# A change to a kernel

A Trainium2 kernel in Tile. Each change is traced through the code before it is run; then its result is given, and at the end why.

## The inputs

From the reference program:

~~~python
D_MODEL = 1024
BATCH = 1
SEQ = 2048
DEPTH = 1
CTX_LEN = 256
GRID_W = 64
ATT_HEADS = 8
ATT_KV_HEADS = 2
ATT_GROUP = ATT_HEADS // ATT_KV_HEADS
ATT_HEAD_DIM = 64
ATT_WIDTH = ATT_HEADS * ATT_HEAD_DIM
ATT_KV_WIDTH = ATT_KV_HEADS * ATT_HEAD_DIM
AXIS_DIM = ATT_HEAD_DIM // 2
ROPE_THETA = 10000.0
Q_BLOCK = 128
HG_HEADS = 4
HG_HEAD_DIM = 128
HG_WIDTH = HG_HEADS * HG_HEAD_DIM
MIX_WIDTH = ATT_WIDTH + HG_WIDTH
CHUNK = 64
D_FF = ((8 * D_MODEL // 3 + 255) // 256) * 256
EPS = 1e-6
IN_SIZES = (ATT_WIDTH, ATT_KV_WIDTH, ATT_KV_WIDTH, HG_WIDTH, HG_WIDTH, HG_WIDTH, HG_WIDTH, HG_WIDTH)
IN_COLS = sum(IN_SIZES)
IN_SPLIT_IDX = tuple(int(v) for v in np.cumsum(IN_SIZES)[:-1])
kernel_name = "hymba_gqa_hgrn2_prefix_dit_block"
_drawn_inputs = setup_inputs
def setup_inputs(seed: int = 0) -> dict:
    key = jax.random.key(seed)
    ks = jax.random.split(key, 17)
    nrm = lambda k, shape, s: jax.random.normal(k, shape, jnp.float32) * s
    return {
        "x": nrm(ks[0], (BATCH, SEQ, D_MODEL), 1.0),
        "c": nrm(ks[1], (BATCH, D_MODEL), 1.0),
        "ctx": nrm(ks[2], (BATCH, CTX_LEN, D_MODEL), 1.0),
        "c_ctx": nrm(ks[3], (D_MODEL,), 1.0),
        "w_mod": nrm(ks[4], (DEPTH, D_MODEL, 6 * D_MODEL), 0.5 * D_MODEL ** -0.5),
        "b_mod": nrm(ks[5], (DEPTH, 6 * D_MODEL), 0.02),
        "g_norm1": 1.0 + nrm(ks[6], (DEPTH, D_MODEL), 0.02),
        "w_in": nrm(ks[7], (DEPTH, D_MODEL, IN_COLS), D_MODEL ** -0.5),
        "g_q": 1.0 + nrm(ks[8], (DEPTH, ATT_HEAD_DIM), 0.02),
        "g_k": 1.0 + nrm(ks[9], (DEPTH, ATT_HEAD_DIM), 0.02),
        "lb_raw": nrm(ks[10], (DEPTH + 1, 2, HG_WIDTH), 0.5),
        "g_hg": 1.0 + nrm(ks[11], (DEPTH, HG_HEAD_DIM), 0.02),
        "w_out": nrm(ks[12], (DEPTH, MIX_WIDTH, D_MODEL), MIX_WIDTH ** -0.5),
        "g_norm2": 1.0 + nrm(ks[13], (DEPTH, D_MODEL), 0.02),
        "w_gu": nrm(ks[14], (DEPTH, D_MODEL, 2 * D_FF), D_MODEL ** -0.5),
        "w_down": nrm(ks[15], (DEPTH, D_FF, D_MODEL), D_FF ** -0.5),
        "g_final": 1.0 + nrm(ks[16], (D_MODEL,), 0.02),
    }
def setup_inputs(seed=0):
    import zlib
    import numpy as np
    out = dict(_drawn_inputs(seed))
    spreads = {}
    factors = {'ctx': 8.0,
     'c_ctx': 7.014,
     'g_norm1': 8.0,
     'g_q': 8.0,
     'g_k': 8.0,
     'lb_raw': 8.0,
     'g_hg': 8.0,
     'g_norm2': 8.0,
     'g_final': 2.861}
    for name, (base, spread) in spreads.items():
        noise = np.random.default_rng([zlib.crc32(name.encode()), seed]).standard_normal(out[name].shape)
        drawn = base * np.exp(spread * noise) if base else spread * noise
        out[name] = __import__('jax').numpy.asarray(drawn.astype(out[name].dtype))
    for name, factor in factors.items():
        out[name] = (out[name] * factor).astype(out[name].dtype)
    return out
~~~

## The kernel

This version passes the check below. Parts that the changes do not touch are left out, as marked.

~~~python
from contextlib import ExitStack
import numpy as np
import concourse.bass as bass
import concourse.tile as tile
from concourse import mybir
from concourse._compat import with_exitstack
F32 = mybir.dt.float32
F32R = mybir.dt.float32r
I32 = mybir.dt.int32
AF = mybir.ActivationFunctionType
ALU = mybir.AluOpType
AX = mybir.AxisListType
P = 128
D = 1024
KT = D // P
T = 2048
NC_TOK = 256
NTOK = T + NC_TOK
DFF = 2816
NFF = DFF // P
# ... lines 21 to 27 left out
SP = 1
# ... lines 29 to 41 left out
LEFT = ("A11", "A12", "A22", "S1", "S2", "S3", "S4")
RIGHT = ("T1", "T2", "T3", "T4")
# ... lines 44 to 53 left out
def block_kernel(ctx: ExitStack, tc: tile.TileContext, a: dict, out: bass.AP, dbg=None):
    nc = tc.nc
    PSUM = bass.MemoryType.PSUM
    f32v = lambda t: t.bitcast(F32)
    def pool(stack, name, bufs=1, space=None, side=None):
        kw = dict(name=name, bufs=bufs, reuse_waits="tile", side=side)
        if space is not None:
            kw["space"] = space
        return stack.enter_context(tc.tile_pool(**kw))
# ... lines 63 to 79 left out
    NHF = NFF // 2
    s_hid = [{n: dram(f"s_hid{j}{n}", [NHF, P, 512]) for n in LEFT} for j in range(2)]
    s_wt = {n: dram(f"s_w{n}", [NHF, P, 512]) for n in RIGHT}
# ... lines 83 to 105 left out
    def columns(sp, ps, name, srcs, dst, tag="rw"):
        n = sum(v.shape[0] for v in srcs)
        rw = sp.tile([P, 512], F32, tag=tag, name=f"rw_{name}", **({"bufs": QE} if tag == "qe" else {}))[:32, :P]
# ... lines 109 to 112 left out
        pt = ps.tile([P, 512], F32, tag="t", name=f"pt_{name}")
        nc.tensor.transpose(pt[:, :n], rw[:n], ident[:n, :n])
        nc.vector.tensor_copy(dst, pt[:, :n])
    with ExitStack() as st:
# ... lines 117 to 126 left out
        columns(sm, ps_t, "b", [a["b_mod"][0, :2 * D].rearrange("(k p) -> k p", p=P)], bcol)
# ... lines 128 to 160 left out
        lr = sm.tile([P, 2, 8], F32, name="lr", bufs=1)
        columns(sm, ps_t, "lb", [a["lb_raw"][l].rearrange("d (h p) -> (d h) p", p=P) for l in range(2)],
                lr.rearrange("p a k -> p (a k)"))
        lm = sm.tile([P, 8], F32, name="lm", bufs=1)
        nc.vector.tensor_tensor(lm, lr[:, 0, :], lr[:, 1, :], op=ALU.max)
        for l in range(2):
            nc.vector.tensor_tensor(lr[:, l, :], lr[:, l, :], lm, op=ALU.subtract)
        nc.scalar.activation(lr, lr, AF.Exp)
        nc.vector.tensor_tensor(lm, lr[:, 0, :], lr[:, 1, :], op=ALU.add)
        nc.vector.reciprocal(lm, lm)
        for l in range(2):
            nc.vector.tensor_tensor(lbc[:, l, :], lr[:, l, :], lm, op=ALU.mult)
    with ExitStack() as st:
        pool(st, "rowpad", side="right").tile([P, 96], F32, name="rowpad")
        wst_p = pool(st, "wst", 1, side="right")
        w_pools = [pool(st, "wA", 1), pool(st, "wB", 1, side="right")]
# ... lines 177 to 183 left out
        xp = ExitStack()
        xpp = pool(xp, "xp", 4, side="right")
        xp2 = pool(xp, "xp2", 1, side="right")
        ps_mm = pool(st, "ps_mm", 4, PSUM)
        nchunk = [0]
        def load_w(pieces):
# ... lines 190 to 193 left out
            for c0, n in pieces:
                nc.sync.dma_start(ws[:, :, o:o + n],
                                  a["w_in"][0, :, c0:c0 + n].rearrange("(k p) c -> p k c", p=P))
# ... lines 197 to 210 left out
        with ExitStack() as p1:
            ps_x = pool(p1, "ps_x", 4, PSUM)
            xh = pool(p1, "xh", 2)
            for gr in list(range(1, NTOK // 256)) + [0]:
                if gr == 0:
                    xp.close()
                    hTc = pool(st, "hTc", side="right")
                    hT[0] = [hTc.tile([P, KT, 256], F32R, name=f"hT{w}0") for w in "hl"]
                    xp2 = pool(p1, "xp3", 2, side="right")
# ... lines 220 to 223 left out
                for j in range(2):
                    xt = (xpp if gr else xp2).tile([P, D], F32, tag="xt", name=f"xt{gr}_{j}")
                    nc.sync.dma_start(xt, src[j * P:(j + 1) * P, :])
                    if gr:
                        jk = xp2.tile([P, D], F32, tag="jk", name=f"jk{gr}_{j}")
# ... lines 229 to 232 left out
                    rs = rstd_from(sm, ss, D, 1, f"x{gr}_{j}")
# ... lines 234 to 240 left out
                for kk in range(KT // 2):
                    pt = ps_x.tile([P, 512], F32, tag="t", name=f"xT{gr}_{kk}")
                    for i in range(2):
                        for j, xt in enumerate(xs):
                            k = 2 * kk + i
                            nc.tensor.transpose(pt[:, i * 256 + j * P:i * 256 + (j + 1) * P],
                                                xt[:, k * P:(k + 1) * P], ident)
                    hh = xh.tile([P, 512], F32, tag="h", name=f"h{gr}_{kk}")
                    for i in range(2):
                        k = 2 * kk + i
                        cs = slice(i * 256, (i + 1) * 256)
                        if kk == 1:
                            nc.scalar.activation(hh[:, cs], pt[:, cs], AF.Identity,
                                                 scale=modc[:, mo, k:k + 1], bias=modc[:, mo + 1, k:k + 1])
                        else:
                            nc.vector.tensor_scalar(hh[:, cs], pt[:, cs], modc[:, mo, k:k + 1],
# ... lines 257 to 262 left out
        evF = pool(st, "evF", 1, side="right")
        qp = pool(st, "qp", 1, side="right")
# ... lines 265 to 291 left out
        def mm_cols(pm, w, b, c0):
            n = sizes[b]
            for k in range(KT):
                for i, (wi, hi) in enumerate(((0, 0), (0, 1), (1, 0))):
                    nc.tensor.matmul(pm[:, :n], w[wi][:, k, c0:c0 + P], hT[b][hi][:, k, :],
                                     start=(k == 0 and i == 0), stop=(k == KT - 1 and i == 2))
        def mm_rows(pm, w, b, j):
            for k in range(KT):
                for i, (wi, hi) in enumerate(((0, 0), (1, 0), (0, 1))):
# ... lines 301 to 313 left out
        def jobs_f(h, w):
            t0 = 0
            for b, n in enumerate(sizes):
# ... lines 317 to 328 left out
        def tiles_of(ctx_too):
            t = 0
            for b, n in enumerate(sizes):
# ... lines 332 to 371 left out
        def qk_side(t, c):
# ... lines 373 to 409 left out
            if isq:
# ... lines 411 to 415 left out
                pt = ps_q.tile([P, 512], F32R, tag="pq", name=f"p{name}")
                for i in range(4):
                    half, pr = i // 2, i % 2
                    o = (1 - half) * n + pr * P
                    nc.tensor.transpose(pt[:, i * P:(i + 1) * P], sk[:, o:o + P], identr)
                nc.scalar.activation(sk, f32v(pt), AF.Copy)
# ... lines 422 to 425 left out
            else:
# ... lines 427 to 432 left out
                pt = ps_q.tile([P, 512], F32R, tag="pq", name=f"p{name}")
                for g in range(2):
                    nc.tensor.transpose(pt[:, g * P:(g + 1) * P], sk[:, g].rearrange("p a d -> p (a d)"),
                                        identr)
                nc.scalar.activation(sf[:, :256], f32v(pt[:, :256]), AF.Copy)
# ... lines 438 to 440 left out
        def first_maxima():
            k0, kq = (w_pools[(len(steps) - 2) % 2].tile([P, KT, 256], F32R, tag=t, name=f"early{t}")
# ... lines 443 to 474 left out
        side = []
# ... lines 476 to 478 left out
        def pump(n):
            if mqueue and next(mqueue[0], 0) == 0:
                mqueue.pop(0)
            since[0] += 1
            if side and len(active) < n and since[0] >= SP:
                active.append(side.pop(0))
                since[0] = 0
            for gen in list(active):
                if next(gen, 0) == 0:
                    active.remove(gen)
        ones_of = lambda c0: [(c0, 256)]
        steps = [None, None,
# ... lines 491 to 493 left out
        steps += [(jobs_f, h, [(C_FF + h * P, P), (C_FB + h * P, P)]) for h in range(NH)]
        steps += [(jobs_i, c, ones_of(C_I + c * 256)) for c in range(2)]
        mods = list(range(8, 24))
        kv, hq = jobs_kv(0, first[0]), jobs_hq(0, first[1])
        for b in range(4):
            for gen, n in ((kv, 4 if b < 3 else 6), (hq, 2)):
                if b == 3 and gen is hq:
                    next(kv, 0)
                    w = load_w(steps[2][2])
                for _ in range(n):
                    next(gen)
        next(hq, 0)
        side += [qk_side(t, None) for t in range(NTOK // P)]
        order = ExitStack()
        order.enter_context(tc.manual_schedule(engines={mybir.EngineType.PE}))
        for i in range(2, len(steps)):
            f, c, _ = steps[i]
            wn = None
            if i in (3, 4):
                side += [qk_side(t + 2, c0) for t in range(NCH) for c0 in (i - 3,)]
# ... lines 514 to 516 left out
            if i == len(steps) - 2:
# ... lines 518 to 522 left out
            if i == len(steps) - 1:
                early = first_maxima()
            for n, _ in enumerate(f(c, w)):
                if i == len(steps) - 1 and n > 2:
                    next(early, 0)
                if n == 1 and i + 1 < len(steps):
                    wn = load_w(steps[i + 1][2])
# ... lines 530 to 534 left out
        while side or active or mqueue:
            pump(PUMP)
        order.close()
    with ExitStack() as st:
        kvp = pool(st, "kvp", 1, side="right")
        qpl = pool(st, "qpl", 1, side="right")
        sm = pool(st, "sma", 3, side="right")
        pp = pool(st, "pp", 6, side="right")
        op = pool(st, "op", 1, side="right")
        ps_st = pool(st, "ps_st", 3, PSUM, side="right")
        ps_av = pool(st, "ps_av", 1, PSUM, side="right")
        hst = ExitStack()
# ... lines 547 to 554 left out
        class Unit:
# ... lines 556 to 562 left out
            def load(self):
                h, u, n = self.h, self.u, self.n
                self.F = up.tile([P, 512, 2], F32, tag="F", name=f"F{h}{u}", bufs=1)
                nc.sync.dma_start(self.F[:, :n, :].rearrange("p t d -> p (t d)"),
                                  s_f[h][:, self.t0 * 2:(self.t0 + n) * 2])
                if u:
                    self.q = up.tile([P, 512], F32, tag="q", name=f"q{h}{u}", bufs=1)
                    nc.sync.dma_start(self.q, s_hq[h][:, (u - 1) * 512:u * 512])
            def prepare(self):
                h, u, n, F = self.h, self.u, self.n, self.F
                M = up.tile([P, 512], F32, tag="M", name=f"M{h}{u}_0", bufs=4)
                C = up.tile([P, 512], F32, tag="C", name=f"C{h}{u}_0", bufs=4)
                pair = "p (j s) -> p j s"
                nc.scalar.activation(M[:, :n].rearrange(pair, s=2), strided(F[:], 0, [[4, n // 2], [3, 2]]),
                                     AF.Identity, scale=-1.0, bias=1.0)
                nc.scalar.activation(C[:, :n].rearrange(pair, s=2), strided(F[:], 1, [[4, n // 2], [1, 2]]),
                                     AF.Identity, scale=-1.0, bias=1.0)
                self.M, self.C, self.T = M, C, F
                if u:
                    self.A = kp.tile([P, 512], F32, tag="A", name=f"A{h}{u}", bufs=6)
                    self.Q = kp.tile([P, 2, 512], F32, tag="Q", name=f"Q{h}{u}", bufs=6)
                    self.kk = up.tile([P, 512], F32, tag="o", name=f"kk{h}{u}", bufs=2)
                    nc.gpsimd.tensor_tensor(self.kk, M, C, op=ALU.add)
                    for d in range(2):
                        getattr(nc, QI).tensor_tensor(self.Q[:, 1 - d, :], self.q, F[:, :, d], op=ALU.mult)
            def diagonal(self):
# ... lines 589 to 592 left out
                nc.scalar.activation(self.A, pa, AF.Copy)
# ... lines 594 to 604 left out
            def level(self, pa=None):
                h, u, n, lv, M, C, Tt = self.h, self.u, self.n, self.lv, self.M, self.C, self.T
                hs = 1 << lv
                nb = n // hs
                if u:
                    nc.vector.copy_predicated(
                        self.A.rearrange("p (c i t) -> p c i t", i=2, t=64),
# ... lines 612 to 614 left out
                C2 = up.tile([P, 512], F32, tag="C", name=f"C{h}{u}_{lv + 1}", bufs=4)
                g4 = nb // 4
                odim = [[4 * hs, g4], [3 * hs, 2], [1, hs]]
                if nb >= 4:
# ... lines 619 to 624 left out
                    nc.scalar.activation(strided(M2[:], hs, cdim), strided(C[:], hs, cdim), AF.Copy)
                    nc.scalar.activation(strided(C2[:], 0, odim), strided(C[:], 0, odim), AF.Copy)
                if u:
                    Q4 = self.Q.rearrange("p d (j s h) -> p d j s h", s=2, h=hs)
                    T3 = Tt[:, :nb, :].rearrange("p (j s) d -> p j s d", s=2)
                    sh = [P, nb // 2, hs]
                    nc.gpsimd.tensor_tensor(Q4[:, 1, :, 1, :], Q4[:, 1, :, 1, :],
                                            T3[:, :, 0, 0][:, :, None].to_broadcast(sh), op=ALU.mult)
                    nc.gpsimd.tensor_tensor(Q4[:, 0, :, 0, :], Q4[:, 0, :, 0, :],
                                            T3[:, :, 1, 1][:, :, None].to_broadcast(sh), op=ALU.mult)
                T2 = up.tile([P, nb // 2, 2], F32, tag=f"T{lv}", name=f"T{h}{u}_{lv}",
                             bufs=8 if lv == 6 else 2)
                nc.vector.tensor_reduce(T2, Tt[:, :nb, :].rearrange("p (j s) d -> p j d s", s=2),
                                        axis=AX.X, op=ALU.mult)
                self.M, self.C, self.T = M2, C2, T2
                self.lv += 1
            def keys(self, d):
                h, u = self.h, self.u
                pk = ps_h.tile([P, 512], F32, tag="h", name=f"pk{h}{u}{d}")
                for c in range(self.nch):
                    src = (self.M, self.C)[(c + d) % 2]
# ... lines 646 to 668 left out
        class Readout:
# ... lines 670 to 686 left out
            def output(self, u):
                h, A, Q = self.h, self.units[u].A, self.units[u].Q
                po = self.po = ps_h.tile([P, 512], F32, tag="h", name=f"po{h}{u}")
                for c in range(3, -1, -1):
                    g = (u - 1) * 4 + c
                    cs = slice(c * P, (c + 1) * P)
                    nc.tensor.matmul(po[:, cs], A[:, cs], self.V[:, g + 2, :], start=True, stop=False)
                    nc.tensor.matmul(po[:, cs], Q[:, 1, cs], self.S[:, g + 2, :], start=False, stop=False)
                    nc.tensor.matmul(po[:, cs], Q[:, 0, cs], self.states.pop(g), start=False, stop=True)
# ... lines 696 to 710 left out
        class Recurrence:
            def __init__(self):
                self.lanes, self.made, self.ctx = {}, {}, {}
                self.V, self.S, self.heads = {}, {}, {}
                self.starts = {1 + 7 * (n // 2) + 3 * (n % 2): n for n in range(4 * NH)}
                self.beside, self.late = iter(()), None
                self.plan = {}
                for n in range(4 * NH):
                    r, h = 8 + 7 * (n // 2) + 3 * (n % 2), n // 4
                    self.at(r, 0, self.close, n, 0)
                    self.at(r, 1, self.close, n, 1)
# ... lines 722 to 728 left out
                    else:
                        self.at(r, 2, self.forward, n)
                        self.at(r, 4, self.readout, h)
                        steps = [(self.chain, 4), (self.output, 4), (self.chain, 3), (self.output, 3),
# ... lines 733 to 735 left out
                        for (f, u), (d, j) in zip(steps, places):
                            self.at(r + d, j, f, h, u)
            def at(self, r, j, f, *args):
                assert (r, j) not in self.plan
                self.plan[r, j] = f, args
# ... lines 741 to 744 left out
            def context(self, h):
                c = self.ctx[h] = Unit(h, 0)
                c.load()
# ... lines 748 to 753 left out
            def close(self, n, d):
                self.made[n].keys(d)
# ... lines 756 to 760 left out
            def forward(self, n):
                self.made[n].forward(self.V[n // 4], self.S[n // 4])
            def readout(self, h):
                self.heads[h] = Readout(h, self.V[h], self.S[h],
                                        {u: self.made[4 * h + u - 1] for u in range(1, 5)}, self.ctx[h])
# ... lines 766 to 771 left out
            def begin(self, r):
                n = self.starts.get(r)
                if n is not None:
                    self.lanes[n % 2] = self.made[n]
# ... lines 776 to 778 left out
                if n is not None:
                    self.made[n] = Unit(n // 4, n % 4 + 1)
                    self.made[n].load()
# ... lines 782 to 784 left out
            def step(self, r, j):
                if self.late is not None and (r, j) in self.plan:
                    self.flush()
                if (r, j) in self.plan:
                    f, args = self.plan.pop((r, j))
                    f(*args)
                if r in self.starts:
                    u = self.made[self.starts[r]]
# ... lines 793 to 816 left out
        class Item:
            def __init__(self, n, qt, g):
                self.n, self.qt, self.g = n, qt, g
                self.nm = f"{qt}_{g}"
                self.pairs, self.sums, self.av = {}, {}, None
            def load(self):
                self.qa = qpl.tile([P, 512], F32R, tag="qa", name=f"qa{self.nm}", bufs=3)
                src = s_q[self.g][self.qt]
                for dup in range(2):
                    nc.sync.dma_start(f32v(self.qa[dup * 64:(dup + 1) * 64, :]),
                                      src[0].rearrange("d h x -> d (h x)"))
# ... lines 828 to 830 left out
            def chunk(self, c):
                if c == 0:
                    self.mn = sm.tile([P, 4, 5], F32, tag="mn", name=f"mn{self.nm}")
                s = ps_mx.tile([P, 512], F32, tag="x", name=f"mx{self.nm}_{c}")
# ... lines 835 to 847 left out
                if c == 17:
                    self.neg = sm.tile([P, 4], F32, tag="neg", name=f"neg{self.nm}")
                    nc.vector.tensor_reduce(self.neg, self.mn, axis=AX.X, op=ALU.min)
            def maxima(self):
                pm = ps_h.tile([P, 512], F32, tag="h", name=f"pn{self.nm}")
                nc.tensor.transpose(pm[:4, :P], self.neg, ident)
                mr = sm.tile([4, P], F32R, tag="mr", name=f"mr{self.nm}", bufs=2)
# ... lines 855 to 857 left out
            def scores(self, k):
                nm = f"{self.nm}_{k}"
                p = k // 2
                if k % 2 == 0:
                    self.pairs[p] = pp.tile([P, 1024], F32, tag="p", name=f"p{self.nm}_{p}")
                s = ps_st.tile([P, 512], F32, tag="s", name=f"s{nm}")
# ... lines 864 to 871 left out
            def add(self, p):
                t = self.sums[p // 3] = op.tile([P, 1024], F32, tag="ps", name=f"ps{self.nm}_{p}")
                nc.gpsimd.tensor_tensor(t, self.pairs[p - 1], self.pairs[p], op=ALU.add)
            def products(self, k0):
                if k0 == 0:
                    self.av = ps_av.tile([P, 512], F32, tag="av", name=f"av{self.nm}")
# ... lines 878 to 885 left out
                for n, t in enumerate((self.sums.pop(b), self.pairs[3 * b + 2])):
# ... lines 887 to 891 left out
            def drain(self):
                self.ot = op.tile([P, 256], F32, tag="ot", name=f"ot{self.nm}")
                nc.scalar.activation(self.ot, self.av[:, :256], AF.Copy)
                self.li = op.tile([P, P], F32, tag="li", name=f"li{self.nm}")
                nc.vector.reciprocal(self.li, self.av[:, 256:384])
            def finish(self, ps, tag):
                pb = ps.tile([P, 512], F32, tag=tag, name=f"pb{self.nm}")
                for e in range(2):
                    nc.tensor.matmul(pb[:, e * P:(e + 1) * P], pick[:, e, :], self.li, start=True, stop=True)
                oo = op.tile([P, 256], F32, tag="oo", name=f"oo{self.nm}")
# ... lines 902 to 924 left out
        chunks, loads = {}, {}
# ... lines 926 to 931 left out
        border = ExitStack()
        border.enter_context(tc.manual_schedule(engines={mybir.EngineType.SP, mybir.EngineType.PE, mybir.EngineType.DVE}))
        items[0].load()
        nc.sync.dma_start(f32v(KS[0]), s_k[0])
        items[1].load()
# ... lines 937 to 943 left out
        for x in range(-6, 0):
            for n, c in chunks.pop(x):
# ... lines 946 to 948 left out
        outputs = {k for k, (f, _) in rec.plan.items() if f == rec.output}
        for x in range(NKT * NIT + 1):
            n, k = divmod(x, NKT)
            item = items[n] if n < NIT else None
            if item is None:
                rec.begin(2 * NIT)
                assert not chunks and not rec.lanes and not rec.plan and rec.late is None
# ... lines 956 to 958 left out
                border.close()
                hst.close()
                p5 = ctx.enter_context(ExitStack())
                ep = pool(p5, "ep", 3)
                wop = pool(p5, "wop")
                wo = [[wop.tile([P, D], F32R, name=f"wo{w}{k}") for w in "hl"] for k in range(KT)]
                gate1 = wop.tile([P, D], F32, name="gate1")
# ... lines 966 to 969 left out
                for k in range(KT):
                    ws = wsp.tile([P, D], F32, tag="ws", name=f"wos{k}")
# ... lines 972 to 975 left out
                nc.sync.dma_start(gate1, rows_bcast(modrow[0, 2 * D:3 * D]))
                mixed = {}
                def mix_token(t):
                    rw = slice(t * P, (t + 1) * P)
                    mx = mp.tile([P, D], F32, tag="mix", name=f"mix{t}")
# ... lines 981 to 987 left out
                    pt = ps_mt.tile([P, 512], F32, tag="t", name=f"mt{t}")
                    for i in range(4):
                        nc.tensor.transpose(pt[:, i * P:(i + 1) * P], mx[:, 512 + i * P:512 + (i + 1) * P], ident)
                    for kk, (src, eng) in enumerate(((mx[:, :512], nc.gpsimd), (pt, nc.vector))):
# ... lines 992 to 1004 left out
            if x == NKT:
                border.close()
                border.enter_context(tc.manual_schedule(engines={mybir.EngineType.PE, mybir.EngineType.DVE}))
            if k == 6 and n + 2 < NIT:
                items[n + 2].load()
# ... lines 1010 to 1014 left out
            for m, c in chunks.pop(x, ()):
# ... lines 1016 to 1020 left out
            made = iter(())
            for hr, j in STEPS.get(k, ()):
# ... lines 1023 to 1028 left out
                if j != 5:
                    next(rec.beside, 0)
                else:
                    made = rec.round()
# ... lines 1033 to 1036 left out
            pending.append(made)
            if k % BATCH == LAGT - 1:
                made = [m for m in pending]
                pending.clear()
                for m in made:
                    next(m, 0)
# ... lines 1043 to 1045 left out
                for m in made:
                    next(m, 0)
    with ExitStack() as st:
        sm = pool(st, "smf", 4, side="right")
        pool(st, "padf", side="right").tile([P, 32], F32, name="padf")
        vA = pool(st, "vA", 8 * KT // 2, side="right")
        tmp = pool(st, "tmp", 10, side="right")
        ps0 = pool(st, "ps0", 4, PSUM, "right")
        t512 = lambda n: tmp.tile([P, 512], F32, tag="x", name=n)
        KH = KT // 2
        raw, V = {}, {}
        serial = [0]
        def slot(pl, dt=F32R):
            serial[0] += 1
            return pl.tile([P, 512], dt, tag="x", name=f"x{serial[0]}")
        def parts(name, src, eng, ph, pl):
            hi, lo = slot(ph), slot(pl)
# ... lines 1063 to 1067 left out
        def project_token(t):
            rw = slice(t * P, (t + 1) * P)
            mh, ml = mixed.pop(t)
            xn = [t512(f"xn{t}{hf}") for hf in range(2)]
            x1 = mp.tile([P, D], F32, tag="x1", name=f"x1_{t}")
# ... lines 1073 to 1076 left out
            for hf in range(2):
                cs = slice(hf * 512, (hf + 1) * 512)
                py = ps_y.tile([P, 512], F32, tag="y", name=f"y{t}_{hf}")
                for k in range(KT):
                    for i, (m, w) in enumerate(((mh, wo[k][0]), (mh, wo[k][1]), (ml, wo[k][0]))):
# ... lines 1082 to 1086 left out
                if hf == 0 and (t + 1) % NCH != NCH // 2:
                    mix_token((t + 1) % NCH)
            nc.sync.dma_start(s_x1[rw, :], x1)
            s1 = sm.tile([P, 1], F32, tag="ss", name=f"ss1_{t}")
            nc.vector.tensor_tensor(s1, ss[:, 0:1], ss[:, 1:2], op=ALU.add)
            rs = rstd_from(sm, s1, D, 1, f"x2_{t}")
            for hf in range(2):
                nc.vector.tensor_scalar(xn[hf], x1[:, hf * 512:(hf + 1) * 512], rs, None, op0=ALU.mult)
            return xn
# ... lines 1096 to 1107 stand in the diff
                    nc.vector.tensor_scalar(x, pt, modc[:, 4, k:k + 1], modc[:, 5, k:k + 1],
                                            op0=ALU.mult, op1=ALU.add)
                if blk < 2:
                    nc.sync.dma_start(s_h2[blk][:, k, :], x)
                else:
                    raw[r, tb, kr] = x
                if blk == 2:
                    parts(("B11", "B21")[r], x, nc.vector if k % 2 else nc.gpsimd, vA, vA)
                if k % 2:
                    yield
        def early_sums():
            for (r, tb), (r0, tb0), (r1, tb1) in (((0, 0), (0, 1), (0, 0)), ((0, 1), (1, 1), (0, 1))):
# ... lines 1120 to 1125 stand in the diff
            xns = []
            for j in range(4):
                xns.append(project_token(blk * 4 + j))
                if j < 2:
                    next(before, 0)
                    next(before, 0)
                else:
                    next(early, 0)
            before = normed_block(blk, xns)
            if blk == 3:
                early = early_sums()
        p5.close()
        wraw = pool(st, "wraw", 2, side="right")
        vB = pool(st, "vB", 6 * KH, side="right")
        ps1 = pool(st, "ps1", 4, PSUM, "right")
        bank = lambda n, p: p.tile([P, 512], F32, tag="b", name=n)
        def build(pair):
            def diff(x, y):
                t = t512(f"d{serial[0]}_{len(V)}")
                nc.vector.tensor_tensor(t, x, y, op=ALU.subtract)
                return t
            if pair == 0:
                V.clear()
                for tb in range(2):
                    for k in range(KT):
                        x = raw[k // KH, tb, k % KH] = slot(vA, F32)
                        nc.sync.dma_start(x, s_h2[tb][:, k, :])
                    yield
                for r, n in enumerate(("B11", "B21")):
                    for k in range(KH):
                        parts(n, raw[r, 0, k], nc.vector, vA, vA)
                    yield
                for _ in early_sums():
                    yield
            T1 = [raw.pop((0, 0, k)) for k in range(KH)]
            for t in T1:
                parts("T1", t, nc.gpsimd if pair else nc.vector, vB, vB)
            yield
            T2 = T1
            for k, t in enumerate(T1):
                nc.vector.tensor_tensor(t, raw[1, 1, k], t, op=ALU.subtract)
            for t in T2:
                parts("T2", t, nc.vector, vB, vB)
            yield
            for k in range(KH):
                parts("B22", raw.pop((1, 1, k)), nc.gpsimd if pair else nc.vector, vB, vB)
            yield
            T4 = [diff(raw.pop((1, 0, k)), T2.pop(0)) for k in range(KH)]
            for k in range(KH):
                parts("T3", raw.pop((0, 1, k)), nc.vector, vA, vA)
            yield
# ... lines 1177 to 1193 stand in the diff
                    def parts(n, src, eng):
                        hi, lo = ((wva if n in ("A11", "A12") else wvb).tile([P, H, P], F32R, tag="v", name=f"{n}{x}{nm}")
                                  for x in "hl")
                        nc.scalar.activation(hi, src, AF.Copy)
                        eng.tensor_tensor(lo, src, f32v(hi), op=ALU.subtract)
                        out[n] = hi, lo
                    def total(n, x, y, op):
                        t = wsum.tile([P, H, P], F32, tag="s", name=f"{n}{nm}")
                        nc.gpsimd.tensor_tensor(t, x, y, op=op)
                        return t
                    parts("A11", a11, nc.vector)
                    parts("A12", a12, nc.vector)
                    yield out
                    s1 = total("S1", a21, a22, ALU.add)
                    parts("S1", s1, nc.gpsimd)
                    s2 = total("S2", s1, a11, ALU.subtract)
                    parts("S2", s2, nc.vector)
                    s4 = total("S4", a12, s2, ALU.subtract)
                    parts("S4", s4, nc.vector)
                    s3 = total("S3", a11, a21, ALU.subtract)
                    parts("S3", s3, nc.gpsimd)
                    parts("A22", a22, nc.gpsimd)
                    yield out
                def product(acc, w, x, start, stop):
                    for k in range(KH):
                        for i, (wi, xi) in enumerate(((0, 0), (0, 1), (1, 0))):
                            nc.tensor.matmul(acc, w[wi][:, k, :], x[xi][k],
                                             start=(start and k == 0 and i == 0),
# ... lines 1222 to 1227 stand in the diff
                    product(A, W["A11"], V["B11"], True, False)
                    r0 = t512(f"r0{pair}_{ff}")
                    nc.scalar.activation(r0, A, AF.Copy)
# ... lines 1231 to 1239 stand in the diff
                    nm = f"{pair}_{ff}"
                    ws, W, A, r0 = nxt
# ... lines 1242 to 1253 stand in the diff
                    r4 = t512(f"r4{nm}")
# ... lines 1255 to 1268 stand in the diff
                    if n + 1 < NFF:
# ... lines 1270 to 1275 stand in the diff
                        store("A22", j, r1)
                        (a11, a21), (a12, a22) = h[0], h[1]
                        s3, s2, s4 = (t512(f"s{i}{nm}") for i in "324")
                        nc.gpsimd.tensor_tensor(s3, a11, a21, op=ALU.subtract)
                        store("S3", j, s3)
                        nc.gpsimd.tensor_tensor(a21, a21, a22, op=ALU.add)
                        store("S1", j, a21)
                        nc.gpsimd.tensor_tensor(s2, a21, a11, op=ALU.subtract)
                        store("S2", j, s2)
                        nc.gpsimd.tensor_tensor(s4, a12, s2, op=ALU.subtract)
                        store("S4", j, s4)
                        h = {}
                        next(side, 0)
        quadrant = lambda r, c, j: a["w_down"][0, (r * NHF + j) * P:(r * NHF + j + 1) * P, c * 512:(c + 1) * 512]
        def right_sums():
            for j in range(NHF):
                b = {}
                for r in range(2):
                    for c in range(2):
                        t = b[r, c] = tmp.tile([P, 512], F32, tag="x", name=f"wq{j}{r}{c}")
                        nc.sync.dma_start(t, quadrant(r, c, j))
                nc.vector.tensor_tensor(b[0, 0], b[0, 1], b[0, 0], op=ALU.subtract)
                nc.sync.dma_start(s_wt["T1"][j], b[0, 0])
                nc.vector.tensor_tensor(b[0, 1], b[1, 1], b[0, 1], op=ALU.subtract)
                nc.sync.dma_start(s_wt["T3"][j], b[0, 1])
                nc.vector.tensor_tensor(b[1, 1], b[1, 1], b[0, 0], op=ALU.subtract)
                nc.sync.dma_start(s_wt["T2"][j], b[1, 1])
# ... lines 1303 to 1309 stand in the diff
                dwb = pool(d2, "dwb", 4)
                y1p = pool(d2, "y1p", 4)
# ... lines 1312 to 1336 stand in the diff
                        hi, lo = (slot(vA) if pair == 0 else
                                  (dwa, dwb)[i % 2].tile([P, 512], F32R, tag="p", name=f"{x}{pair}_{i}{f}")
                                  for x in ("dh", "dl"))
                        nc.scalar.activation(hi, src, AF.Copy)
                        nc.vector.tensor_tensor(lo, src, f32v(hi), op=ALU.subtract)
                        ready[i].append((hi, lo))
                ys, sss = {}, {}
                row = lambda tb, t: slice(((pair * 2 + tb) * 4 + t) * P, ((pair * 2 + tb) * 4 + t + 1) * P)
                def rows(tb, t):
                    y = ys[tb, t] = (y0p, y1p)[tb].tile([P, D], F32, tag="y", name=f"y{pair}{tb}{t}")
                    nc.sync.dma_start(y, s_x1[row(tb, t), :])
                def square(tb, cb, t):
                    cs = slice(cb * 512, (cb + 1) * 512)
                    if (tb, t) not in sss:
                        sss[tb, t] = sm.tile([P, 2], F32, tag="ssd", name=f"ssf{pair}{tb}{t}", bufs=8)
                    x = t512(f"sq{pair}{tb}{cb}{t}")
                    nc.scalar.activation(x, ys[tb, t][:, cs], AF.Square, accum_out=sss[tb, t][:, cb:cb + 1])
                def norm(tb, t):
                    s1 = sm.tile([P, 1], F32, tag="ss", name=f"ss1f{pair}{tb}{t}")
                    nc.vector.tensor_tensor(s1, sss[tb, t][:, 0:1], sss[tb, t][:, 1:2], op=ALU.add)
                    return rstd_from(sm, s1, D, 1, f"xf{pair}{tb}{t}")
                def emptied(n, acc, t):
                    tb, cb = plan[n][5]
                    last = n == len(plan) - 1
                    cs = slice(cb * 512, (cb + 1) * 512)
                    y = ys[tb, t]
                    x = t512(f"yg{pair}{n}{t}")
# ... lines 1364 to 1378 left out
                                                       op0=ALU.mult, op1=ALU.mult)
                        nc.scalar.activation(y[:, 512:], y[:, 512:], AF.Copy, scale=rs)
                        nc.sync.dma_start(out[0, row(1, t), :], y)
                def mms(i, t):
                    n, j = steps[i]
                    start, stop = plan[n][3:5]
                    (lh, ll), (rh, rl) = ready[i]
                    for f, (l, r) in enumerate(((lh, rh), (lh, rl), (ll, rh))):
# ... lines 1387 to 1394 stand in the diff
                for i, (n, j) in enumerate(steps):
                    bk, start = plan[n][2:4]
# ... lines 1397 to 1404 stand in the diff
                        rows((i - 2) // 4, (i - 2) % 4)
                    if i == 10:
                        nc.sync.dma_start(gfin, rows_bcast(a["g_final"]))
                    if i < len(steps) - kept:
                        for t in range(4):
                            mms(i, t)
                    if pending:
                        emptied(*pending.pop(0))
                    if j == NHF - 1 and n < len(plan) - 1:
                        pending += [(n, cur[t], t) for t in range(4)]
                    if i >= 4 and i % 6 == 0:
                        next(side, 0)
                for t in range(4):
# ... lines 1418 to 1430 stand in the diff
    col = np.tile(np.arange(64, dtype=np.float32), T // 64)
    ar, ac = row[:, None] * inv, col[:, None] * inv
    ang = np.concatenate([ar, ar, ac, ac], axis=-1).astype(np.float32).astype(np.float64)
    sgn = np.concatenate([-np.ones(16), np.ones(16)] * 2)
    rope = np.stack([np.cos(ang), np.sin(ang) * sgn], axis=1).astype(np.float32)
    i = np.arange(P)
    mask = np.stack(
        [((i[:, None] >> lv) ^ (i[None, :] >> lv)) == 1 for lv in range(7)], axis=1
# ... lines 1439 to 1441 left out
_INS = ["x", "c", "ctx", "c_ctx", "w_mod", "b_mod", "g_norm1", "w_in", "g_q", "g_k", "lb_raw",
        "g_hg", "w_out", "g_norm2", "w_gu", "w_down", "g_final"]
_OUTS = [((1, T, D), "float32")]
def kernel(**inputs):
# ... lines 1446 to 1455 left out
    outs = [nc.dram_tensor(f"out_{i}_dram", s, mybir.dt.from_np(np.dtype(d)), kind="ExternalOutput").ap()
            for i, (s, d) in enumerate(_OUTS)]
# ... lines 1458 to 1461 left out
~~~

## The check

Each version is built for the chip and then run in the instruction-level simulator with its race detector on. The run must end, and the outputs must be finite and agree with the reference within bounds. A version can fail by a data race, a semaphore race, a deadlock, NaN or inf, wrong values, a read of memory that it has not written, or a refusal by the build. The simulator fills memory that was never written with NaN and refuses most reads of bytes that still belong to an earlier tile. Tile gives a tile its slot at its first write; tiles of one tag take their slots in the order in which the code first writes them, while other ready work may be reordered; a deadlock over slots is found when the kernel is built. The race detector takes semaphore waits and drains, with what follows from them, as order. Queue order serves between TensorE's matmuls and transposes, except in the row-tile case below; on another engine it does not order a compute instruction's write after an earlier compute instruction's read, whatever the distance. It also counts as data races, when nothing orders them, two engines on one PSUM bank and 32-partition quadrant, reads included; two matmuls from different row tiles of one tiling mode into one bank and quadrant; and two Pool instructions in which different Q7 cores both read or both write the same 16 partitions, the cores being counted from each operand's start partition. A wait on an engine's compute instruction covers its earlier compute instructions. Most reads of SBUF or PSUM bytes last written under another tensor's name are refused, padding included.

## Change 1, to the kernel above

~~~diff
--- before.py
+++ after.py
@@ -1096,12 +1096,12 @@
         def normed_block(blk, xns):
             tb = blk % 2
             for k in range(KT):
-                pt = ps0.tile([P, 512], F32, tag="b", name=f"nt{blk}_{k}")
+                pt = (ps1 if blk == 1 else ps0).tile([P, 512], F32, tag="b", name=f"nt{blk}_{k}")
                 for j in range(4):
                     o = k % 4 * P
                     nc.tensor.transpose(pt[:, j * P:(j + 1) * P], xns[j][k // 4][:, o:o + P], ident)
                 r, kr = divmod(k, KT // 2)
-                x = slot(vA if blk >= 2 else ep if blk == 0 else vB, F32)
+                x = slot(vA if blk >= 2 else ep if blk == 0 else spare["x"], F32)
                 if blk == 1 and k % 2:
                     nc.scalar.activation(x, pt, AF.Identity, scale=modc[:, 4, k:k + 1], bias=modc[:, 5, k:k + 1])
                 else:
@@ -1120,6 +1120,7 @@
                 for k in range(KH):
                     nc.vector.tensor_tensor(raw[r, tb, k], raw[r0, tb0, k], raw[r1, tb1, k], op=ALU.subtract)
                 yield
+        spare = {}
         before = iter(())
         early = iter(())
         for blk in (2, 3, 0, 1):
@@ -1177,17 +1178,31 @@
             for t in T4:
                 parts("T4", t, nc.gpsimd if pair else nc.vector, vA, vA)
             yield
-        def hidden(pair, side, made):
+        order = [j + half * NHF for j in range(NHF) for half in range(2)]
+        fetched = {}
+        def fetch(pair, ff):
+            gu = fetched[pair, ff] = [wraw.tile([P, KT, P], F32, tag=f"w{ab}", name=f"w{pair}_{ff}{ab}")
+                                      for ab in range(2)]
+            for ab, w in enumerate(gu):
+                c0 = ab * DFF + ff * P
+                nc.sync.dma_start(w, a["w_gu"][0, :, c0:c0 + P].rearrange("(k p) c -> p k c", p=P))
+        SPE = mybir.EngineType.SP
+        loads = ExitStack()
+        def fixed_loads(on):
+            if on:
+                loads.enter_context(tc.manual_schedule(engines={SPE}))
+            else:
+                loads.close()
+        def hidden(pair, side, made, tail):
             with ExitStack() as d1:
                 wva = pool(d1, "wva", 8)
                 wsum = pool(d1, "wsum", 4)
                 wvb = pool(d1, "wvb", 12)
+                if pair:
+                    spare["x"] = pool(d1, "hx", 4)
                 def weights(ff):
                     nm = f"{pair}_{ff}"
-                    g, u = (wraw.tile([P, KT, P], F32, tag=f"w{ab}", name=f"w{nm}{ab}") for ab in range(2))
-                    for ab, w in enumerate((g, u)):
-                        c0 = ab * DFF + ff * P
-                        nc.sync.dma_start(w, a["w_gu"][0, :, c0:c0 + P].rearrange("(k p) c -> p k c", p=P))
+                    g, u = fetched.pop((pair, ff))
                     H = KT // 2
                     a11, a12, a21, a22 = g[:, :H], g[:, H:], u[:, :H], u[:, H:]
                     out = {}
@@ -1222,6 +1237,8 @@
                                              stop=(stop and k == KH - 1 and i == 2),
                                              skip_group_check=True)
                 def first(ff):
+                    if (pair, ff) not in fetched:
+                        fetch(pair, ff)
                     ws = weights(ff)
                     W = next(ws)
                     A = bank(f"pA{pair}_{ff}", ps0)
@@ -1231,9 +1248,13 @@
                     return ws, W, A, r0
                 def store(n, j, t):
                     nc.sync.dma_start(s_hid[pair][n][j], t)
-                order = [j + half * NHF for j in range(NHF) for half in range(2)]
+                border = ExitStack()
+                if pair:
+                    border.enter_context(tc.manual_schedule(engines={mybir.EngineType.PE}))
                 with tc.high_priority():
                     nxt = first(order[0])
+                    if (pair, order[1]) not in fetched:
+                        fetch(pair, order[1])
                 h = {}
                 for n, ff in enumerate(order):
                     half, j = divmod(ff, NHF)
@@ -1242,12 +1263,16 @@
                     B, C = (bank(f"p{b}{nm}", ps1) for b in "BC")
                     if n:
                         next(ws)
+                    if n == 2 and not pair:
+                        fixed_loads(False)
+                    if n == NFF - 1 and pair:
+                        fixed_loads(True)
+                    if n == NFF - 1:
+                        tail()
                     product(C, W["A12"], V["B21"], True, True)
                     nc.vector.tensor_tensor(r0, C, r0, op=ALU.add)
                     nc.scalar.activation(r0, r0, AF.Silu)
                     if n == 0:
-                        for _ in before:
-                            pass
                         next(ws)
                         next(made, 0)
                     product(B, W["S1"], V["T1"], True, False)
@@ -1255,14 +1280,17 @@
                     nc.scalar.activation(r4, B, AF.Copy)
                     next(made, 0)
                     product(A, W["S2"], V["T2"], False, False)
+                    next(before, 0)
                     r1 = t512(f"r1{nm}")
                     nc.scalar.activation(r1, A, AF.Copy)
                     next(made, 0)
                     product(B, W["S4"], V["B22"], False, True)
+                    next(before, 0)
                     nc.vector.tensor_tensor(r1, B, r1, op=ALU.add)
                     nc.scalar.activation(r1, r1, AF.Silu)
                     next(made, 0)
                     product(A, W["S3"], V["T3"], False, False)
+                    next(before, 0)
                     nc.vector.tensor_tensor(r4, A, r4, op=ALU.add)
                     nc.gpsimd.tensor_tensor(r1, r1, r4, op=ALU.mult)
                     next(made, 0)
@@ -1270,6 +1298,10 @@
                         nxt = first(order[n + 1])
                     product(A, W["A22"], V["T4"], False, True)
                     nc.vector.tensor_tensor(r0, A, r0, op=ALU.mult)
+                    if n == 0:
+                        for _ in before:
+                            pass
+                        border.close()
                     h[half] = r0, r1
                     store(("A11", "A12")[half], j, r0)
                     if half:
@@ -1303,7 +1335,23 @@
                 nc.vector.tensor_tensor(b[1, 0], b[1, 0], b[1, 1], op=ALU.subtract)
                 nc.sync.dma_start(s_wt["T4"][j], b[1, 0])
                 yield
-        def down(pair, side):
+        AHEAD = 4
+        direct = {"B11": (0, 0), "B21": (1, 0), "B22": (1, 1)}
+        plan = [("A11", "B11", "A", True, False, (0, 0)), ("S1", "T1", "B", True, False, (1, 1)),
+                ("S2", "T2", "A", False, False, (0, 1)), ("S4", "B22", "B", False, True, (0, 1)),
+                ("S3", "T3", "A", False, False, (1, 1)), ("A12", "B21", "C", True, True, (0, 0)),
+                ("A22", "T4", "A", False, True, (1, 0))]
+        steps = [(n, j) for n in range(len(plan)) for j in range(NHF)]
+        raws = {}
+        def load(pair, i):
+            if i >= len(steps):
+                return
+            n, j = steps[i]
+            ln, rn = plan[n][:2]
+            t = raws[pair, i] = wraw.tile([P, D], F32, tag=f"w{i % 2}", name=f"lr{pair}_{i}")
+            nc.sync.dma_start(t[:, :512], s_hid[pair][ln][j])
+            nc.sync.dma_start(t[:, 512:], quadrant(*direct[rn], j) if rn in direct else s_wt[rn][j])
+        def down(pair, side, tail):
             with ExitStack() as d2:
                 y0p = pool(d2, "y0p", 4)
                 dwa = pool(d2, "dwa", 4)
@@ -1312,25 +1360,11 @@
                 rowp = pool(d2, "rowp")
                 gate2 = rowp.tile([P, D], F32, name=f"gate2{pair}")
                 gfin = rowp.tile([P, D], F32, name=f"gfin{pair}")
-                direct = {"B11": (0, 0), "B21": (1, 0), "B22": (1, 1)}
-                plan = [("A11", "B11", "A", True, False, (0, 0)), ("S1", "T1", "B", True, False, (1, 1)),
-                        ("S2", "T2", "A", False, False, (0, 1)), ("S4", "B22", "B", False, True, (0, 1)),
-                        ("S3", "T3", "A", False, False, (1, 1)), ("A12", "B21", "C", True, True, (0, 0)),
-                        ("A22", "T4", "A", False, True, (1, 0))]
-                steps = [(n, j) for n in range(len(plan)) for j in range(NHF)]
-                raws, ready = {}, {}
-                def load(i):
-                    if i >= len(steps):
-                        return
-                    n, j = steps[i]
-                    ln, rn = plan[n][:2]
-                    t = raws[i] = wraw.tile([P, D], F32, tag=f"w{i % 2}", name=f"lr{pair}_{i}")
-                    nc.sync.dma_start(t[:, :512], s_hid[pair][ln][j])
-                    nc.sync.dma_start(t[:, 512:], quadrant(*direct[rn], j) if rn in direct else s_wt[rn][j])
+                ready = {}
                 def exact(i):
                     if i >= len(steps):
                         return
-                    t = raws.pop(i)
+                    t = raws.pop((pair, i))
                     ready[i] = []
                     for f in range(2):
                         src = t[:, f * 512:(f + 1) * 512]
@@ -1387,8 +1421,9 @@
                         nc.tensor.matmul(cur[t], l[:, t * P:(t + 1) * P], r, start=(start and j == 0 and f == 0),
                                          stop=(stop and j == NHF - 1 and f == 2), skip_group_check=True)
                 with tc.high_priority():
-                    for i in range(3):
-                        load(i)
+                    for i in range(AHEAD):
+                        if (pair, i) not in raws:
+                            load(pair, i)
                     exact(0)
                 banks, pending = {}, []
                 kept = 2 if pair else 4
@@ -1397,8 +1432,14 @@
                     if j == 0 and start:
                         banks[bk] = [bank(f"pd{pair}{bk}{t}", ps0 if bk == "A" else ps1) for t in range(4)]
                     cur = banks[bk]
-                    load(i + 3)
                     exact(i + 1)
+                    load(pair, i + AHEAD)
+                    if i == 12 and pair:
+                        fixed_loads(False)
+                    if i == len(steps) - 6 and pair:
+                        fixed_loads(True)
+                    if i == len(steps) - kept:
+                        tail()
                     if i == 0:
                         nc.sync.dma_start(gate2, rows_bcast(modrow[0, 5 * D:6 * D]))
                     if 2 <= i < 10:
@@ -1418,13 +1459,19 @@
                     for i in range(len(steps) - kept, len(steps)):
                         mms(i, t)
                     emptied(len(plan) - 1, cur[t], t)
-        hidden(1, right_sums(), build(1))
+        def loads_down(pair):
+            for i in range(AHEAD):
+                load(pair, i)
+        def loads_hidden():
+            for ff in order[:2]:
+                fetch(0, ff)
+        hidden(1, right_sums(), build(1), lambda: loads_down(1))
         todo = build(0)
-        down(1, todo)
+        down(1, todo, loads_hidden)
         for _ in todo:
             pass
-        hidden(0, iter(()), iter(()))
-        down(0, iter(()))
+        hidden(0, iter(()), iter(()), lambda: None)
+        down(0, iter(()), lambda: None)
 def _constants():
     inv = np.float32(10000.0) ** (-np.arange(0, 32, 2, dtype=np.float32) / np.float32(32))
     row = np.repeat(np.arange(T // 64, dtype=np.float32), 64)
~~~

### Trace

1. Hunks in order.
 - `normed_block`: block 1 takes `pt` from `ps1` and `x` from `spare["x"]`.
 - `order`, `fetch`, `fixed_loads`, `loads` become outer names. `hidden` gains `tail` and, for pair 1, a pool `hx` of 4 slots.
 - `weights` pops `fetched`. `first` fetches if needed, and `order[1]` is fetched up front.
 - PE order is fixed for the first trip of `hidden(1)`. `before` is spread over that trip instead of run whole.
 - `plan`, `steps`, `load`, `raws` move out of `down`. The load distance goes from 3 to 4, after `exact(i + 1)`.
 - SP order is fixed in two windows, and next-phase loads are issued by `tail()`.

2. Names. `normed_block(1, xns)` is a generator made on the last trip of `(2, 3, 0, 1)`. Block 0's generator gets four `next` calls during block 1, which matches its four yields (k = 1, 3, 5, 7). Block 1's body therefore first runs inside `hidden(1)`, after `ps1` exists and after `spare["x"] = pool(d1, "hx", 4)`. The rebound `order`, `steps` and `loads` belonged to finished sections. `quadrant` is assigned before any `load` call. No name is unbound.

3. Space. `d1` held wva 8, wsum 4 and wvb 12 tiles of 2 KiB: 16384 + 8192 + 24576 = 49152 bytes. With `hx` 8192 it is 57344. `d2` holds y0p 16384, dwa 8192, dwb 8192, y1p 16384 and rowp 8192, again 57344. Both sit on the same outer pools (wraw, vB, tmp, vA), so the new `d1` is no larger than the `d2` that already fits. PSUM keeps `ps0` 4 and `ps1` 4 banks.

4. `wraw` has tags w0 and w1 with 2 slots each of 4 KiB. In `hidden`, `fetch(order[0])` and `fetch(order[1])` fill both. Trip n = 1 calls `first(order[2])`, displacing the tiles of `order[0]`, whose last readers came with `next(ws)` in trip 0. At n = 21, `if n: next(ws)` emits the last readers of both weight tiles before `tail()`. Then loads 0 and 2 (w0), 1 and 3 (w1) displace tiles whose readers are all earlier in the code.

5. `down`, first trips: raws 0..3 are loaded and `exact(0)` has run. Trip 0 runs `exact(1)`, then `load(4)` into the slot of raw 0, already read. Middle trip 40: `exact(41)`, then `load(44)` over raw 40, read by `exact(40)`. Last for pair 1: 77 steps, `kept = 2`, so `tail()` is at i = 75 after `exact(76)`. Raws 73 to 76 then have all their readers emitted, and the four weight tiles of `loads_hidden` can take their slots. In `hidden(0)` both fetches are found in `fetched`; `down(0)` finds no raws and loads four itself.

6. Does an early load read scratch before it is written? Loads 0..3 read `s_hid[1]["A11"][0..3]`, stored on trips 0, 2, 4, 6, and `w_down` directly. `fetch` reads `w_gu`, an input. `s_wt["T1"]` is first wanted at step 11; the eleven `next(side, 0)` calls on half 1 finish all 11 rows by n = 21. Tile tracks these DRAM accesses as before.

7. SP windows: n = 21 of `hidden(1)` to i = 12 of `down(1)`; i = 71 to n = 2 of `hidden(0)`. Each opening has its close, and for pair 0 none reopens. Could fixed order jam? Each DMA in the window waits on instructions earlier in the code: the tail loads on steps 4 and 5's readers, the stores on r0/r1 and sums. None needs a later SP instruction.

8. The tight place is `tmp`, 10 slots. Block 1's eight `xn` tiles used to be released early in trip 0; now they live on. With r0 and r4 the count is 10. `r1 = t512(...)` is the eleventh, while only k = 0, 1 have been transposed. Does it jam under the fixed PE order? r1 is an ACT write, so PE goes on: `product(B, W["S4"], V["B22"], ...)` needs only B22 parts in vB (T1 8 + T2 8 + B22 8 = 24 slots). ACT is not in the fixed set, so those parts are not held behind r1. The next `next(before, 0)` transposes k = 2, 3, after which the four half-0 `xn` tiles (`k // 4 == 0`) are free and r1 gets a slot.

9. Next come the T4 differences d0..d3 with three slots left: d0, d1, d2 fit and d3 waits. `product(A, W["S3"], V["T3"], ...)` needs 8 vA slots for T3. vA's 32 hold 16 raws and 16 of B11/B21. raw[1,1] frees 4 after B22; d0..d2 each free raw[1,0,k] and T1[k], 6 more: 10, enough for 8 without d3. So S3 runs, `r1 * r4` frees r4, and d3 takes it.

10. T4 parts need 8 vA slots: 2 left over, 4 from raw[0,1], 2 after d3, exactly 8. They release d0..d3, so the next r0 gets a slot, and `product(A, W["A22"], V["T4"], ...)` runs. Only then come k = 6, 7, releasing half 1. Nothing before them needs those four slots, provided a slot is any free one; Tile's allocator draws from a free pool. A strict ring would give d0 a half-1 slot and jam, but the allocator is not a ring.

11. `ps1` in that trip: B is held until r1 is added, C is freed by the r0 addition, leaving three banks for `pt`. Evictions to `hx` go on DVE (even k) or ACT (odd k), then a DMA to `s_h2[1]`. Four hx slots recycle on that DMA. Both engines may read PSUM, as the Trainium skill's PSUM page states, and `pt` tiles have their own banks. After three `next` calls (k = 0..5), the final loop emits k = 6, 7, so `s_h2[1]` is complete before `build(0)` reads it in `down(1)`.

12. Values: products and their start flags keep their order per bank. The tiles of `ps1` share a tag but not a live bank, so a transpose into `pt` cannot clear the accumulation bits of B.

13. Weighing: the riskiest new access is r1 and d0..d3 in `tmp` while block 1's `xn` tiles are live under fixed PE order; it is closed by the second `next(before, 0)` after the S4 product and by the release of r4. The counts close with no slack in vA and tmp, so a deadlock at build is the residual risk; no race or wrong value appears. The forecast is that it should pass.

Verdict before the run: it passes the check (chance of passing: 77 in 100).

### Result

The version passed the check.

## Why change 1 passed

A near version deadlocked:

~~~text
DeadlockException: Deadlock detected!
Tile hb0_21658 (needed by I-21659, InstTensorScalarPtr from kernel.py::1108) is waiting for a slot of tag 'x' of pool 'tmp' (bufs=10); all of that tag's slots are held by r01_0_21541, r41_0_21619, xn40_21088, xn41_21089, xn50_21209, xn51_21210, xn60_21330, xn61_21331, xn70_21419, xn71_21420.
Tile nt1_3_21707 (needed by I-21708, InstMatmult from kernel.py::1102) is waiting for a slot of tag 'b' of pool 'ps0' (bufs=4); all of that tag's slots are held by nt1_0_21653, nt1_1_21661, nt1_2_21699, pA1_0_21528.
[cut]
~~~

From that version to this one:

~~~diff
--- before.py
+++ after.py
@@ -1097,10 +1097,10 @@
             tb = blk % 2
             for k in range(KT):
-                pt = ps0.tile([P, 512], F32, tag="b", name=f"nt{blk}_{k}")
+                pt = (ps1 if blk == 1 else ps0).tile([P, 512], F32, tag="b", name=f"nt{blk}_{k}")
                 for j in range(4):
                     o = k % 4 * P
                     nc.tensor.transpose(pt[:, j * P:(j + 1) * P], xns[j][k // 4][:, o:o + P], ident)
                 r, kr = divmod(k, KT // 2)
-                x = slot(vA if blk >= 2 else ep, F32) if blk != 1 else t512(f"hb{k}")
+                x = slot(vA if blk >= 2 else ep if blk == 0 else spare["x"], F32)
                 if blk == 1 and k % 2:
                     nc.scalar.activation(x, pt, AF.Identity, scale=modc[:, 4, k:k + 1], bias=modc[:, 5, k:k + 1])
@@ -1121,4 +1121,5 @@
                     nc.vector.tensor_tensor(raw[r, tb, k], raw[r0, tb0, k], raw[r1, tb1, k], op=ALU.subtract)
                 yield
+        spare = {}
         before = iter(())
         early = iter(())
@@ -1198,4 +1199,6 @@
                 wsum = pool(d1, "wsum", 4)
                 wvb = pool(d1, "wvb", 12)
+                if pair:
+                    spare["x"] = pool(d1, "hx", 4)
                 def weights(ff):
                     nm = f"{pair}_{ff}"
~~~

The tight place is `tmp`, with 10 slots, in the first trip of `hidden(1)`: eight `xn` tiles of block 1 plus r0 and r4 fill it. The four half-0 `xn` tiles (xn40, xn50, xn60, xn70) become free only after the transposes of k = 3 (`xns[j][k // 4]`).

The near version's message shows that full list, with hb0 waiting for `tmp`. There `x` was `t512(f"hb{k}")`, so nt1_0 could not be emptied. nt1_0, nt1_1, nt1_2 and pA1_0 then held all four `ps0` banks, and nt1_3 waited. hb0 needs an `xn` release, that release needs nt1_3, and nt1_3 needs a bank freed: a cycle.

Here `x` comes from `spare["x"] = pool(d1, "hx", 4)`. Four slots cover k = 0..3, so the transposes reach k = 3 without asking `tmp` for anything. Half 0 is released, r1 gets its slot, and the work goes on. `pt` in `ps1` leaves three banks beside B and takes the transposes out of A's pool. With `ps1` but hb still in `tmp`, B and nt1_0..2 would likely fill `ps1` just the same (not run), so `hx` is the decisive change.

The rule, from the check and the message: a tile gets its slot at its first write, and a cycle over slots is found at the build. The near version thus gave no program for a chip.

The trace in hindsight. Step 8 decided it: 8 `xn` + r0 + r4 = 10, and r1 waits until k = 2, 3 are transposed. The near version's message prints exactly those ten holders. Step 11 supplies the other half, the `hx` slots and three `ps1` banks.

Recounted: 57344 bytes in both `d1` and `d2`; 24 slots in vB; 32 in vA; 10 freed for T3; 8 for T4; `tail()` at i = 75.

Steps 8 to 10 rest partly on the unprinted body of `parts`, on ACT not being held behind r1, and on slots drawn from a free pool; the pass settles that the build finds no cycle. Step 7's claim about the SP windows is also settled as to deadlock.

To carry over. When a generator that holds tiles is spread between other work under a fixed engine order, count the tag's slots at each new first write, and check that the instructions which release the held tiles need no slot of that same full tag, neither themselves nor through the work that must come before them or free the banks they need.
